# A change to a kernel

A Trainium2 kernel in raw Bass. Each change is traced through the code before it is run; then its result is given, and at the end why.

## The inputs

From the reference program:

~~~python
D_MODEL = 1024
BATCH = 1
SEQ = 512
DEPTH = 2
BLOCK_Q = 128
EPS = 1e-6
NEG_INF = -1e30
ROPE_THETA = 10000.0
MLA_HEADS = 8
MLA_Q_RANK = 256
MLA_KV_RANK = 128
MLA_NOPE = 64
MLA_ROPE = 32
MLA_QK = MLA_NOPE + MLA_ROPE
MLA_V = 64
SB_HEADS = 8
SB_DIM = 64
SB_WIDTH = SB_HEADS * SB_DIM
FOX_HEADS = 16
FOX_DIM = 64
FOX_WIDTH = FOX_HEADS * FOX_DIM
D_FF = ((8 * D_MODEL // 3 + 255) // 256) * 256
EVEN_IN = MLA_Q_RANK + MLA_KV_RANK + MLA_ROPE + 3 * SB_WIDTH
EVEN_OUT = MLA_HEADS * MLA_V + SB_WIDTH
ODD_IN = 3 * FOX_WIDTH + FOX_HEADS
ODD_OUT = FOX_WIDTH
DEPTH_2 = 1
N_MEM = 256
MLSTM_HEADS = 4
MLSTM_HEAD_DIM = D_MODEL // MLSTM_HEADS
MLSTM_DIM = MLSTM_HEADS * MLSTM_HEAD_DIM
MLSTM_CHUNK = 128
CONV_WIDTH = 4
SGU_GROUPS = 8
SGU_GROUP_DIM = D_MODEL // SGU_GROUPS
SGU_DIM = SGU_GROUPS * SGU_GROUP_DIM
SGU_CHUNK = 128
N_BRANCH = 2
IN_WIDTHS = (2 * MLSTM_DIM, MLSTM_DIM, MLSTM_DIM, MLSTM_HEADS, MLSTM_HEADS, SGU_DIM, SGU_DIM, N_BRANCH * D_MODEL)
def setup_inputs(seed=0):
    out = dict(first_inputs(seed))
    for name, value in second_inputs(seed + 1).items():
        if name != "x":
            out[name + "_2"] = value
    return out
def setup_inputs(seed=0):
    import zlib
    import numpy as np
    out = dict(_drawn_inputs(seed))
    spreads = {}
    factors = {'l0_mla_q_a_norm': 3.482,
     'l0_mla_q_norm': 2.677,
     'l0_mla_k_norm': 2.927,
     'norm_mix_g_2': 4.083,
     'b_gate_2': 8.0,
     'conv_b_2': 35.214,
     'mh_norm_g_2': 8.0,
     'sgu_norm_g_2': 5.923,
     'b_s_2': 5.2,
     'norm_x_g_2': 8.0,
     'norm_mem_g_2': 8.0,
     'norm_moe_g_2': 3.078,
     'b_rg_2': 29.988,
     'b_re_2': 19.912,
     'norm_f_g_2': 7.947}
    for name, (base, spread) in spreads.items():
        noise = np.random.default_rng([zlib.crc32(name.encode()), seed]).standard_normal(out[name].shape)
        drawn = base * np.exp(spread * noise) if base else spread * noise
        out[name] = __import__('jax').numpy.asarray(drawn.astype(out[name].dtype))
    for name, factor in factors.items():
        out[name] = (out[name] * factor).astype(out[name].dtype)
    return out
~~~

## The kernel

This version passes the check below. Parts that the changes do not touch are left out, as marked.

~~~python
from contextlib import ExitStack
import numpy as np
import concourse.bass as bass
from concourse import mybir
F32 = mybir.dt.float32
I32 = mybir.dt.int32
F32R = mybir.dt.float32r
U32 = mybir.dt.uint32
ALU = mybir.AluOpType
ACT = mybir.ActivationFunctionType
AX = mybir.AxisListType.X
P = 128
S = 512
# ... lines 14 to 62 left out
    def wait(self, n=None):
# ... lines 64 to 71 left out
def kernel_body(nc, I, out):
# ... lines 73 to 79 left out
    with ctx:
# ... lines 81 to 84 left out
        ident = sb("ident", [P, P])
        tri = sb("tri", [P, P])
        ones = sb("ones", [P, P])
        maskz = sb("maskz", [P, S])
# ... lines 89 to 144 left out
        ps = ctx.enter_context(nc.psum_tensor("ps", [P, NBANK, BANK], F32))
# ... lines 146 to 246 left out
        def high(eng, p):
            raw, full, w, _ = pieces[p]
# ... lines 249 to 255 left out
        def low(dve, p):
            raw, _, w, _ = pieces[p]
            dve.wait_ge(w_hi, p + 1)
            dve.tensor_tensor(w.l, raw, w.high_f, ALU.subtract).then_inc(w_lo, 1)
        class Quarters:
            def __init__(self):
                self.l0 = use(w_lq, 3)
            def high(self, act, p, q):
                raw, full, w, _ = pieces[p]
# ... lines 265 to 270 left out
            def low(self, dve, p, q):
                raw, _, w, _ = pieces[p]
# ... lines 273 to 333 left out
        class Norm:
# ... lines 335 to 366 left out
            def sums_dve(self, dve, gr, g):
                dve.wait_ge(n_col, self.st0 + 1)
                dve.tensor_scalar(rx[:, :], ps[:, gr.bank(g), 0:NT], 1.0 / D, EPS, ALU.mult, ALU.add).then_inc(n_var, 1)
                if self.row:
                    dve.wait_ge(n_rx, self.st0 + 1)
                    dve.tensor_tensor(sq_row.rearrange("p (t s) -> p t s", t=NT),
                                      ident[:, :].rearrange("p (o s) -> p o s", o=1).to_broadcast([P, NT, P]),
# ... lines 374 to 409 left out
        class Thin(Cols):
# ... lines 411 to 421 left out
            def turn_pe(self, pe, rows):
                pe.wait_ge(t_ev, self.c0 + 1)
                self.gr.wait_free(pe, self.g0 + 1)
                for t in range(NT):
                    m = pe.transpose(self.turned(t), rows[:, t * P:t * P + P], ident[0:self.n, 0:self.n])
# ... lines 427 to 435 left out
        def plain_stage(jobs, gr, norm, norm_job, norm_g, split, meet=True):
            order = [job for job, _, _, _ in jobs]
            normed = [n for n, (_, _, _, kind) in enumerate(jobs) if kind]
# ... lines 439 to 475 left out
        def out_stage(src, wts, gain, row=True, before=None, ready=None, low_at=A0 + 4096, low_rows=False):
# ... lines 477 to 491 left out
            def pe(pe, ch):
                for g in range(8):
# ... lines 494 to 497 left out
                    for j in range(4):
                        m = pe.transpose(ps[:, g, j * P:j * P + P],
                                         src[:, t, (4 * h + j) * P:(4 * h + j + 1) * P], ident[:, :])
# ... lines 501 to 572 left out
        def ffn(norm, before, wg, wu, wd, gain, row=True):
# ... lines 574 to 598 left out
            split = Split([job for job, _, _ in jobs], before)
# ... lines 600 to 684 left out
        class Attention:
# ... lines 686 to 711 left out
            def pe_preps(self, pe, v):
                for n, (at, _, blocks, _, _) in enumerate(self.preps):
                    if at == v:
# ... lines 715 to 718 left out
                        for t, b in enumerate(blocks):
                            m = pe.transpose(ps[0:b.shape[1], self.prep_bank, t * P:t * P + P], b, ident[:, :])
# ... lines 721 to 731 left out
            def pe_turn(self, pe, u, v):
                npt = len(self.pt_banks)
                if 0 <= u < self.units:
# ... lines 735 to 737 left out
                    if self.shared:
                        pe.wait_ge(s_pre, self.pre0 + sum(at <= v for at, _, _, _, _ in self.preps))
                    for j in range(self.length(u) // P):
                        m = pe.transpose(self.turned(u, j * P, j * P + P), self.Pb[:, u % 4, j * P:j * P + P],
                                         ident[:, :])
# ... lines 743 to 757 left out
            def act_preps(self, act, v):
                for n, (at, done, _, d, gain) in enumerate(self.preps):
# ... lines 760 to 797 left out
            def dve(self, dve, ch, v):
                units, mlstm, length = self.units, self.mlstm, self.length
                last = 4 <= v < units + 4 and len(self.vb) > 1
                if v < units:
# ... lines 802 to 804 left out
                    if mlstm:
# ... lines 806 to 808 left out
                        ch(dve.tensor_tensor_reduce(self.E[:, v % 4, 0:L], ps[:, 7, 0:L], maskz[:, S - L:S], 1.0, -3e38,
# ... lines 810 to 813 left out
                    else:
                        dve.wait_ge(s_sc, self.sc0 + v + 1)
                        if length is causal:
                            ch.mark(dve.tensor_tensor_reduce(bank, bank, maskz[:, S - L:S], 1.0, -3e38,
# ... lines 818 to 853 left out
        class Columns(Attention):
# ... lines 855 to 872 left out
            def pe_turn(self, pe, u):
                if 0 <= u < self.units:
# ... lines 875 to 877 left out
                    for j in range(self.length(u) // P):
                        m = pe.transpose(self.turned(u, j * P, j * P + P), self.Pb[:, u % 4, j * P:j * P + P],
                                         ident[:, :])
# ... lines 881 to 893 left out
            def peak(self, dve, ch, v, bank, m1):
                ch(dve.tensor_tensor_reduce(bank, bank, maskz[:, S - self.length(v):S], 1.0, -3e38,
# ... lines 896 to 997 left out
        def consts_po(po, ch):
            for m, val in ((ident, 0.0), (tri, 1.0), (ones, 1.0), (maskz, 0.0), (nhalf, -0.5)):
# ... lines 1000 to 1003 left out
            ch.mark(po.affine_select(out=ident[:, :], in_=ident[:, :], compare_op=ALU.not_equal, fill=1.0,
# ... lines 1005 to 1007 left out
            ch.mark(po.affine_select(out=maskz[:, S - P:S], in_=maskz[:, S - P:S], compare_op=ALU.is_ge, fill=NEG,
# ... lines 1009 to 1071 left out
        if on(1):
# ... lines 1073 to 1116 left out
            def l0_pe(pe, ch):
                pe.wait_ge(c_id, 1)
                pe.wait_ge(cst, 16 * NROW)
                pe.transpose(ps[0:P, gc.bank(0), 0:64], crow[0:64, 0:P], ident[0:64, 0:64]).then_inc(c_gn, 1)
                def turn_x(k):
                    pe.wait_ge(x_at[k // 2], 16)
                    gx.wait_free(pe, k)
                    for t in range(NT):
                        m = pe.transpose(ps[:, gx.bank(k), t * P:t * P + P], x_rows[:, t, k * P:k * P + P], ident[:, :])
# ... lines 1126 to 1130 left out
                def turn_rank(pe):
                    gr0.wait_free(pe, CC)
                    pe.wait_ge(c_row, 16 * (len(crows) - NROW + 1))
                    pe.transpose(ps[0:P, gr0.bank(CC), 0:95], crow[0:95, P:2 * P], ident[0:95, 0:95]).then_inc(c_gn, 1)
                    gr0.wait_taken(pe, 2)
                    gr0.wait_taken(pe, 3)
                    for j in range(3):
                        gr0.wait_free(pe, RT + j)
                        for t in range(NT):
                            m = pe.transpose(ps[:, gr0.bank(RT + j), t * P:t * P + P], cq0[:, t, j * P:j * P + P],
                                             ident[:, :])
# ... lines 1142 to 1361 left out
            def sb_turn(pe, u):
                if 0 <= u < U0:
# ... lines 1364 to 1366 left out
                    for j in range(causal(u) // P):
                        m = pe.transpose(ps[:, 5, j * P:j * P + P], Pb2[:, u % 4, j * P:j * P + P], ident[:, :])
# ... lines 1369 to 1432 left out
            def keep_going(pe, v, n):
                for _ in range(n if v < 4 else 0):
                    pe.matmul(ps[:, 5, :], ident[:, :], sbk[:, 0, :], start=True, stop=True)
# ... lines 1436 to 1482 left out
        nothing = maskz[:, 0:256].rearrange("p (o c) -> p o c", o=1).to_broadcast([P, 4, 256])
# ... lines 1484 to 1637 left out
        if on(5):
# ... lines 1639 to 1664 left out
            def mp_pe(pe, ch):
# ... lines 1666 to 1673 left out
                for t in range(NT):
                    m = pe.transpose(ps[0:LH, rows_mix.bank(23), t * P:t * P + P], FG[:, 1, t, 8:12], ident[:, :])
# ... lines 1676 to 1759 left out
            def exponents(pe, h):
                return pe.matmul(ps[:, 7, :], ident[0:LH, h:h + 1].to_broadcast([LH, P]), CTm[0:LH, :],
# ... lines 1762 to 1782 left out
            for (_, kind, _, _), g0 in zip(spec, at_group):
# ... lines 1784 to 1788 left out
            gj = [Rows(gr2, g0, low_x, NT, [(kpc(w[:, c0:c0 + 512]), 0)], 512)
                  for (c0, _, _, _), g0 in zip(spec, at_group)]
# ... lines 1791 to 1834 left out
            def mg_pe(pe, ch):
                for j, job in enumerate(gj):
                    job.pe(pe)
                    if j == OG:
                        pe.wait_ge(l_ws, 16)
                        for q in range(2):
                            gr2.wait_free(pe, WT + q)
                            for g in range(4):
                                m = pe.transpose(bank2(WT + q)[:, g * P:g * P + P], wsr[:, 4 * q + g, :], ident[:, :])
# ... lines 1844 to 1868 left out
            def mg_act(act, ch):
# ... lines 1870 to 1873 left out
                for j, (job, (_, kind, half, _)) in enumerate(zip(gj, spec)):
# ... lines 1875 to 1887 left out
                    if j == GB:
                        act.wait_ge(q_mr, 1)
                        for t in range(MT):
                            act.activation(diag[:, t, :], ident[:, :], ACT.Copy,
# ... lines 1892 to 1929 left out
            def mg_dve(dve, ch):
# ... lines 1931 to 1946 left out
                for j, (job, (_, kind, half, bcol)) in enumerate(zip(gj, spec)):
# ... lines 1948 to 2026 left out
        if on(6):
# ... lines 2028 to 2043 left out
            xsplit = Split([job for job, _, _, _ in jobs], split)
# ... lines 2045 to 2060 left out
        if on(7):
# ... lines 2062 to 2093 left out
            KEPT = [maskz[:, :], moe(1536, 512)]
            pick = [moe(5632 + t * P, P) for t in range(3)] + [rank1[:, :]]
            extra = early_work(2752, NE)
            before_e = early_work(2784, NE)
            shift = early_work(2816, NE)
            row0 = early_work(2848, NE)
            val = early_work(2880, 16)
            hits = early_work(2912, NOVER, NE)
            xn = moe(1920, NT, D)
            chosen = early_work(3392, NT, P)
            chosen_by_block = early_work(3392, 2 * NT, BL)
            first_rank = early_work(3904, NT, 2)
            rowu = sb("rowu", [P, 2 * NT], U32)
            rowg = sb("rowg", [P, 2 * NT], U32)
            rw = Weights([(kpc(I["w_rg_2"][0]), 0), (kpc(I["w_re_2"][0]), NGR)], KD, P, 1)
            split.w.append(rw)
            gt = Groups(8, "X")
            for g in range(8):
                gt.freed[g] = norm.freed if g == 1 else (None, 0)
            m_lt, m_lg, m_as, m_rk, m_e1, m_e2 = (sem(n) for n in ("m_lt", "m_lg", "m_as", "m_rk", "m_e1", "m_e2"))
            m_xt, m_id, m_is, m_sel = (sem(n) for n in ("m_xt", "m_id", "m_is", "m_sel"))
            y_tr, y_ev, m_lr, m_bc, m_sl = (sem(n) for n in ("y_tr", "y_ev", "m_lr", "m_bc", "m_sl"))
            m_fr, m_fe = sem("m_fr"), sem("m_fe")
            m_xn, m_row, m_done, m_sc = sem("m_xn"), sem("m_row"), sem("m_done"), sem("m_sc")
            m_xr = [sem("m_xr0"), sem("m_xr1")]
            m_gl, m_gs, m_ul, m_us, m_dn, m_hz = (sem(n) for n in ("m_gl", "m_gs", "m_ul", "m_us", "m_dn", "m_hz"))
            w_raw = w_moe + [sem(f"w_raw{i}") for i in range(NS, NR)]
            def b3(v, n):
                return v.rearrange("p (a o) -> p a o", o=1).to_broadcast([P, v.shape[1], n])
            def first_of(dve, ch, oh, vals, m, n, tmpv):
                ch(dve.tensor_reduce(m, vals, AX, ALU.max))
                ch(dve.tensor_tensor(oh, vals, b3(m, n), ALU.is_equal))
                ch(dve.tensor_tensor(oh, oh, desc[:, NE - n:NE].rearrange("p (o c) -> p o c", o=1
                                                                          ).to_broadcast([P, NT, n]), ALU.mult))
                ch(dve.tensor_reduce(tmpv, oh, AX, ALU.max))
                ch(dve.tensor_tensor(oh, oh, b3(tmpv, n), ALU.is_equal))
            order = [(0, 0), (0, 1)]
            for n in range(NB):
                order += [(n + 1, 0), (n + 1, 1), (n, 2)] if n + 1 < NB else [(n, 2)]
            for n in range(NB, NE + NOVER):
                order += [(n, j) for j in range(3)]
            place_of = {m: i for i, m in enumerate(order)}
            def piece(n, j, half):
                return 4 * n + 2 * j + half
            def rows_of(n):
                return n // 2 if n < NE else NE // 2 + n - NE
            def side_of(n):
                return n % 2 if n < NE else 0
            def raw_matrix(i):
                return raws[i % NR].rearrange("p (k c) -> p k c", c=(EF, EF, D)[order[i][1]])
            def split_of(p):
                w = raw_matrix(place_of[p // 4, p % 4 // 2])
                at = 2 * PIECE * (p % NPB)
                h = p % 2
                return w[:, 4 * h:4 * h + 4, :], Pair(*(area(PB, at + o, 4, EF, dt=F32R) for o in (0, PIECE)))
            def rows_pe(pe, t):
                for c in range(2):
                    for j in range(4):
                        to = ps[:, 2 + 2 * (t % 3) + c, j * P:j * P + P]
                        pe.matmul(to, late_x.h[:, 4 * c + j, t * P:t * P + P], identR[:, :], start=True, stop=False)
                        m = pe.matmul(to, late_x.l[:, 4 * c + j, t * P:t * P + P], identR[:, :], start=False, stop=True)
                m.then_inc(m_xt, 1)
            def router_pe(pe):
                def need(k):
                    if k == KD - 1:
                        norm.sums_pe(pe, gt, 1)
                    norm.need(pe)(k)
                rw.product(pe, lambda r, w, i, k: (w[:, i, :], late_x[:, k, :]), lambda r: ps[:, 0, :],
                           lambda r: gt.wait_free(pe, 0), need)
                pe.wait_ge(m_id, 1)
                for t in range(3):
                    gt.wait_free(pe, 2 + 2 * t)
                    gt.wait_free(pe, 3 + 2 * t)
                    rows_pe(pe, t)
                    if t == 0:
                        gt.wait_taken(pe, 1)
                        pe.wait_ge(m_lt, 1)
                        for c in range(NT):
                            m = pe.transpose(ps[:, 1, (NGR + NE) * c:(NGR + NE) * (c + 1)],
                                             LT[0:NGR + NE, c * P:c * P + P], ident[0:NGR + NE, 0:NGR + NE])
# ... lines 2174 to 2179 stand in the diff
                pe.matmul(ps[:, 0, 0:wide], tri[:, :], flat, start=True, stop=False)
# ... lines 2181 to 2187 stand in the diff
                    for t in range(NT):
# ... lines 2189 to 2195 stand in the diff
                    act.activation(XR[0][:, c * 512:c * 512 + 512], ps[:, 2 + c, :], ACT.Copy).then_inc(m_fe, 1)
            def router_act(act, ch):
                act.activation(identR[:, :], ident[:, :], ACT.Copy).then_inc(m_id, 1)
                split_high(act, 0)
                act.wait_ge(mm, rw.m0 + 1)
                norm.wait_col(act)
                for t in range(NT):
                    act.wait_ge(m_xt, t + 1)
                    b = 2 + 2 * (t % 3)
                    act.activation(xn[:, t, :].rearrange("p (b c) -> p b c", b=2), ps[:, b:b + 2, :], ACT.Copy,
                                   scale=rx[:, t:t + 1]).then_inc(m_xn, 1)
                split_high(act, 1)
                split_high(act, 2)
                act.wait_ge(m_e1, 1)
                ch(act.activation(T4, T4, ACT.Exp))
                act.activation(s1[:, 5, :], s1[:, 5, :], ACT.Exp).then_inc(m_e2, 1)
            def router_dve(dve, ch):
                norm.sums_dve(dve, gt, 1)
                dve.wait_ge(mm, rw.m0 + 1)
                dve.tensor_copy(LT[0:NGR + NE, :], ps[0:NGR + NE, 0, :]).then_inc(m_lt, 1)
                ch.mark(dve.memset(As[:, NT, :], 0.0))
                ch.mark(dve.tensor_scalar(row0, eidx[:, :], float(BL), -1.0, ALU.mult, ALU.add))
                dve.wait_ge(m_lg, 1)
                norm.wait_col(dve)
                for t in range(NT):
                    ch.mark(dve.scalar_tensor_tensor(out=LG[:, t, :],
                                                     in0=ps[:, 1, t * (NGR + NE):(t + 1) * (NGR + NE)],
                                                     scalar=rx[:, t:t + 1], in1=rbias[:, :],
                                                     op0=ALU.mult, op1=ALU.add))
                ch.wait()
                G, Ee = LG[:, :, 0:NGR], LG[:, :, NGR:NGR + NE]
                m1, m2, gm_, w_ = s1[:, 0, :], s1[:, 1, :], s1[:, 2, :], s1[:, 3, :]
                T1 = T32[:, 0:NT, :]
                first_of(dve, ch, GO, G, gm_, NGR, w_)
                ch.mark(dve.tensor_tensor(T4, G, b3(gm_, NGR), ALU.subtract))
                ch(dve.tensor_scalar(GO, GO, 1.0, 1e30, ALU.subtract, ALU.mult))
                Eg = Ee.rearrange("p t (g e) -> p t g e", e=EPG)
                for g in range(NGR):
                    ch.mark(dve.tensor_tensor(Eg[:, :, g, :], Eg[:, :, g, :],
                                              GO[:, :, g:g + 1].to_broadcast([P, NT, EPG]), ALU.add))
                ch.wait()
                first_of(dve, ch, A2[:, 0:NT, :], Ee, m1, NE, w_)
                ch(dve.scalar_tensor_tensor(out=T1, in0=A2[:, 0:NT, :], scalar=-2e30, in1=Ee,
                                            op0=ALU.mult, op1=ALU.add))
                first_of(dve, ch, A2[:, NT:2 * NT, :], T1, m2, NE, w_)
                dve.tensor_tensor(As[:, 0:NT, :], A2[:, 0:NT, :], A2[:, NT:2 * NT, :], ALU.add).then_inc(m_as, 1)
                dve.tensor_tensor(s1[:, 5, :], m2, m1, ALU.subtract).then_inc(m_e1, 1)
                split_low(dve, 0)
                dve.wait_ge(m_rk, 1)
                RK = ps[:, 0, 0:P].rearrange("p (t e) -> p t e", t=NT)
                ch(dve.tensor_tensor(first_rank, RK[:, :, 0:2], As[:, 0:NT, 0:2], ALU.mult))
                wide = [P, 2 * NT, BL]
                dve.tensor_tensor(chosen_by_block,
                                  rank1[:, 0:BL].rearrange("p (o s) -> p o s", o=1).to_broadcast(wide),
                                  first_rank.rearrange("p t b -> p (t b)").rearrange("p (a o) -> p a o", o=1
                                                                                    ).to_broadcast(wide),
                                  ALU.is_equal).then_inc(m_sel, 1)
                cnt = ps[:, 0, P:P + NE]
                magic = 1.5 * 2.0 ** 23
                ch(dve.tensor_scalar(extra, cnt, 1.0 / BL, -1.0 / BL - 0.5 + 0.5 / BL, ALU.mult, ALU.add))
                ch(dve.tensor_scalar(extra, extra, magic, magic, ALU.add, ALU.max))
                ch(dve.tensor_scalar(extra, extra, magic, None, ALU.subtract))
                ch(dve.tensor_tensor_scan(before_e, ones[:, 0:NE], extra, 0.0, ALU.mult, ALU.add))
                ch.mark(dve.tensor_tensor(ROW, RK, row0.rearrange("p (o e) -> p o e", o=1).to_broadcast([P, NT, NE]),
                                          ALU.add))
                ch(dve.tensor_tensor(shift, before_e, extra, ALU.subtract))
                ch(dve.tensor_tensor(shift, shift, eidx[:, :], ALU.subtract))
                ch(dve.tensor_scalar(shift, shift, float(BL), float((NE - 1) * BL), ALU.mult, ALU.add))
                ch(dve.scalar_tensor_tensor(out=T1, in0=RK, scalar=BL + 0.5,
                                            in1=shift.rearrange("p (o e) -> p o e", o=1).to_broadcast([P, NT, NE]),
                                            op0=ALU.is_gt, op1=ALU.mult))
                ch(dve.tensor_tensor(ROW, ROW, T1, ALU.add))
                for k in range(2):
                    ch.mark(dve.tensor_tensor(T32[:, NT * k:NT * k + NT, :], A2[:, NT * k:NT * k + NT, :], ROW,
                                              ALU.mult))
                ch.wait()
                ch(dve.tensor_reduce(rowi, T32, AX, ALU.add))
                dve.tensor_copy(rowu[:, :], rowi).then_inc(m_row, 1)
                split_low(dve, 1)
                dve.wait_ge(m_e2, 1)
# ... lines 2276 to 2289 left out
            def ex_po(po, ch):
                norm.root_po(po)
                for t in range(NT):
                    po.wait_ge(m_xn, t + 1)
# ... lines 2294 to 2313 left out
            def turn_rows(pe, m):
# ... lines 2315 to 2318 left out
                for half in range(2):
                    if m:
                        pe.wait_ge(m_gxl, 2 * (m - 1) + half + 1)
                    for j in range(4):
                        t = pe.transpose(ps[:, 2 + half, j * P:j * P + P],
                                         XR[m % 2].rearrange("p (s k) -> p k s", k=KD)[:, 4 * half + j, :], ident[:, :])
# ... lines 2325 to 2376 left out
            def turn(pe, n):
# ... lines 2378 to 2382 left out
                for j in range(4):
                    m = pe.transpose(ps[:, 1, j * P:j * P + P], HB.rearrange("p (s k) -> p k s", k=4)[:, j, :],
                                     ident[:, :])
# ... lines 2386 to 2415 left out
            def turn_back(pe, i):
                t, c = divmod(i, 2)
                pe.wait_ge(*((y_ev, i) if i else (m_done, 1)))
                for j in range(4):
                    m = pe.transpose(ps[:, 0, j * P:j * P + P], xT[:, 4 * c + j, t * P:t * P + P], ident[:, :])
# ... lines 2421 to 2426 left out
            def last_rows(dve, ch):
# ... lines 2428 to 2442 left out
                for t in range(NT):
                    m = dve.tensor_scalar(pick[t], ident[:, :], row_last[:, t:t + 1], None, ALU.mult)
# ... lines 2445 to 2692 left out
        def _(pe):
            run(pe, 0, phase)
        @block.scalar
        def _(act):
            run(act, 1, ach)
        @block.vector
        def _(dve):
            run(dve, 2, vch)
        @block.gpsimd
        def _(po):
            run(po, 3, pch)
        @block.sync
        def _(sp):
# ... lines 2706 to 2711 left out
            for c, (loads, kt, n, _) in enumerate(chunks):
# ... lines 2713 to 2799 left out
~~~

## The check

Each version is built for the chip and then run in the instruction-level simulator with its race detector on. The run must end, and the outputs must be finite and agree with the reference within bounds. A version can fail by a data race, a semaphore race, a deadlock, NaN or inf, wrong values, a read of memory that it has not written, or a refusal by the build. The simulator fills memory that was never written with NaN and refuses most reads of bytes that still belong to an earlier tile. The race detector takes semaphore waits and drains, with what follows from them, as order. Queue order serves between TensorE's matmuls and transposes, except in the row-tile case below; on another engine it does not order a compute instruction's write after an earlier compute instruction's read, whatever the distance. It also counts as data races, when nothing orders them, two engines on one PSUM bank and 32-partition quadrant, reads included; two matmuls from different row tiles of one tiling mode into one bank and quadrant; and two Pool instructions in which different Q7 cores both read or both write the same 16 partitions, the cores being counted from each operand's start partition. A wait on an engine's compute instruction covers its earlier compute instructions. Most reads of SBUF or PSUM bytes last written under another tensor's name are refused, padding included.

## Change 1, to the kernel above

~~~diff
--- before.py
+++ after.py
@@ -2174,6 +2174,8 @@
                         m.then_inc(m_lg, 1)
                 pe.wait_ge(m_xn, 1)
                 rows_pe(pe, 3)
+                pe.wait_ge(m_xn, 2)
+                keep_busy(pe, 1)
                 pe.wait_ge(m_as, 1)
                 flat = As.rearrange("p t e -> p (t e)")
                 wide = P + NE
@@ -2181,7 +2183,11 @@
                 for d in range(1, NT + 1):
                     m = pe.matmul(ps[:, 0, NE * d:wide], ones[:, :], flat[:, 0:wide - NE * d], start=False, stop=(d == NT))
                 m.then_inc(m_rk, 1)
+            def keep_busy(pe, n):
+                for _ in range(n):
+                    pe.matmul(ps[:, 5, :], ident[:, :], maskz[:, :], start=True, stop=True)
             def first_rows_pe(pe):
+                keep_busy(pe, 2)
                 pe.wait_ge(m_xn, NT)
                 pe.wait_ge(m_sel, 1)
                 for c in range(2):
@@ -2189,7 +2195,9 @@
                         m = pe.matmul(ps[:, 2 + c, :], chosen[:, t, :], xn[:, t, c * 512:c * 512 + 512],
                                       start=(t == 0), stop=(t == NT - 1))
                     m.then_inc(m_fr, 1)
+                keep_busy(pe, 0)
                 turn_rows(pe, 0)
+                keep_busy(pe, 0)
             def first_rows_act(act):
                 for c in range(2):
                     act.wait_ge(m_fr, c + 1)
~~~

### Trace

1. The diff, hunk by hunk.
 - Hunk 1, `router_pe`: after `rows_pe(pe, 3)` it adds `pe.wait_ge(m_xn, 2)` and one `keep_busy` matmul, ahead of `pe.wait_ge(m_as, 1)`.
 - Hunk 2: it defines `keep_busy(pe, n)`, which issues n matmuls `ps[:, 5, :]` from `ident` and `maskz` with start and stop set. It also calls `keep_busy(pe, 2)` at the head of `first_rows_pe`.
 - Hunk 3: two calls with n = 0, on either side of `turn_rows(pe, 0)`.
 - No semaphore, buffer or increment is new. Bank 5 gains three writes; `ident` and `maskz` gain three reads.

2. Hunk 3 first, as it closes at once: `for _ in range(n)` with n = 0 emits nothing.

3. Name lookup: `router_pe` calls `keep_busy` above its definition. Both are local functions of the same enclosing body and the engine programs run later through `run(pe, 0, phase)`, so the name is bound by then.

4. Operand legality. `ps[:, 5, :]` is 128 partitions by one 2 KiB bank, 512 fp32. `ident` is [128,128], stationary. `maskz` is [P, S] = [128,512], moving. K = 128, M = 128, N = 512 and one output bank: the PSUM page of the Trainium skill allows one matmul output up to one bank. `keep_going` has the same output shape with `ident` as stationary operand. No accumulation group is left open, since start and stop are both set.

5. Who else holds bank 5? `rows_pe` writes banks `2 + 2 * (t % 3) + c`: t=0 gives 2, 3; t=1 gives 4, 5; t=2 gives 6, 7; t=3 gives 2, 3 again. Only t=1 touches bank 5. Its reader is ACT, `ps[:, b:b + 2, :]` with b = 4, followed by `.then_inc(m_xn, 1)`, which brings m_xn from 1 to 2. The PSUM page says that a TensorE write and a ScalarE read in one bank and quadrant collide. Does the first added matmul come after that read? `pe.wait_ge(m_xn, 2)` stands directly before it, and the increment sits on the reading instruction itself, so the order holds. `pe.wait_ge(m_xn, 1)` alone would not have covered it.

6. The other ACT reads in flight: t=2 reads banks 6, 7 and t=3 reads 2, 3. DVE reads banks 0 and 1 (`LT` copy, `LG`, `RK`, `cnt`). `first_rows_act` reads banks 2 and 3. None meets bank 5 while the three matmuls run.
 The two matmuls in `first_rows_pe` precede `pe.wait_ge(m_xn, NT)`, but that queue has already passed m_xn ≥ 2, provided `router_pe` runs first; the call order is left out.

7. Does the new wait make a cycle? m_xn = 2 needs ACT at t=1, hence m_xt ≥ 2, `mm` and `norm.wait_col`. m_xt reaches 2 with `rows_pe(1)`, issued earlier on PE. The router product and `norm.sums_pe` also come earlier. ACT has only `split_high(act, 0)` before the loop, and its wait for `m_e1` comes after the loop. DVE does its norm sums first. Nothing ACT needs for m_xn = 2 is issued behind the new wait.

8. Is bank 5 consumed later as a partial sum? The garbage is finite: an identity times `maskz`, whose entries are 0 or NEG (-1e30), gives 0 or about -1e30 in fp32 range. Any later product beginning with start=True overwrites it; those expert products are left out. PE order serves between them, as all are on one row tile. The added matmuls touch no bits in bank 0, where the `tri`/`ones` accumulation runs.

9. The moving operand: is `maskz` still stable? `consts_po` writes all of it (memset, then `affine_select` on the last P columns), and attention reads it on DVE before PE continues through waits on that work. Phase 7, however, sets `KEPT = [maskz[:, :], moe(1536, 512)]`, so it is reused as storage under its own name. A KEPT write not ordered after the three reads would be a write-after-read race. The printed lines of `router_act`, `router_dve`, `first_rows_act` and `first_rows_pe` never write KEPT. The reads all precede the matmuls that increment `m_fr`, and a wait on those or on the increment of any later PE matmul or transpose covers them. The KEPT writers are left out; nothing printed puts one earlier.

10. Weighing. Bank 5 against the ACT read at t=1 is the riskiest new access, and `pe.wait_ge(m_xn, 2)` closes it exactly. The waits stay acyclic and the values are discarded. The remaining doubt is the unseen first write of KEPT[0], likely in the expert work behind PE increments. A pass is the forecast.

Verdict before the run: it passes the check (chance of passing: 86 in 100).

### Result

The version passed the check.

## Why change 1 passed

A near version failed with a data race:

~~~text
PsumBankConflict: PSUM bank conflict (core 0): Activation READ(ps) and the earlier PE WRITE(ps) both use PSUM bank 7, partitions 0-31, and nothing orders them: the earlier instruction is PE instruction #8573 and engine Activation is only synchronized with PE instructions through #8555.
Prior Instruction I-10396 :  PE Matmult out=[dt.float32@ps_set+3584:[[4096, 128], [1, 512]]] in=[dt.float32@maskz_set:[[512, 128], [1, 512]], dt.float32@ident_set:[[128, 128], [1, 128]]] start_tensor_calc=True stop_tensor_calc=True tile_size=(128, 128) tile_position=(0, 0) 
[cut]
~~~

From that version to this one:

~~~diff
--- before.py
+++ after.py
@@ -2175,5 +2175,6 @@
                 pe.wait_ge(m_xn, 1)
                 rows_pe(pe, 3)
-                keep_busy(pe, 2)
+                pe.wait_ge(m_xn, 2)
+                keep_busy(pe, 1)
                 pe.wait_ge(m_as, 1)
                 flat = As.rearrange("p t e -> p (t e)")
@@ -2185,7 +2186,7 @@
             def keep_busy(pe, n):
                 for _ in range(n):
-                    pe.matmul(ps[:, 7, :], ident[:, :], maskz[:, :], start=True, stop=True)
+                    pe.matmul(ps[:, 5, :], ident[:, :], maskz[:, :], start=True, stop=True)
             def first_rows_pe(pe):
-                keep_busy(pe, 3)
+                keep_busy(pe, 2)
                 pe.wait_ge(m_xn, NT)
                 pe.wait_ge(m_sel, 1)
~~~

The weak place is PSUM bank 5. `rows_pe(pe, 1)` fills banks 4 and 5, and ACT reads them at t=1 through `ps[:, b:b + 2, :]` with b = 4. That read carries `.then_inc(m_xn, 1)`, taking m_xn to 2. The added `pe.wait_ge(m_xn, 2)` precedes all three writes to bank 5, provided `router_pe` runs before `first_rows_pe`.

The near version aimed five matmuls of the same operands at bank 7. ACT reads banks 6 and 7 at t=2, which only m_xn = 3 would cover. There PE had passed just `pe.wait_ge(m_xn, 1)` before `keep_busy(pe, 2)`. The message names that pair: an Activation read of `ps` and PE instruction #8573, a Matmult from `maskz` and `ident` into offset 3584 = 7 × 512. ACT was synchronized only through #8555. The 16 matmuls of `rows_pe(pe, 3)` fit in that gap, so #8573 is likely a `keep_busy` matmul in `router_pe`.

The deciding rule stands in the check and in the Trainium skill's PSUM page: two engines on one bank and quadrant must be ordered, reads included.

On a chip. No chip run of this version is shown, and a pass in the simulator leaves that open.

The trace in hindsight. The forecast was right. Step 5 decided it: m_xn = 2 covers the t=1 read of banks 4 and 5, where m_xn = 1 would not. One step is false in a detail. Step 7 says "ACT has only `split_high(act, 0)` before the loop"; the `identR` copy, the `mm` wait and `norm.wait_col` also stand there, and no cycle follows from them. Steps 6, 8 and 9 rested on left-out lines: the call order, later use of bank 5, the value of NEG, and the writers of `KEPT`. The pass settles for the simulator the doubt over `KEPT[0]`, the call order and the absence of a deadlock.

To carry over. When filler matmuls are added to a PSUM bank that another engine has still to evacuate, find which trip reads that bank's earlier data and check that TensorE is ordered after that read, as by a wait for that trip's increment, before the first filler write.
